# A change to a kernel

A Trainium2 kernel in Tile. Each change is traced through the code before it is run; then its result is given, and at the end why.

## The inputs

From the reference program:

~~~python
D_MODEL = 1024
BATCH = 1
SEQ = 256
DEPTH = 2
MEM_LEN = 256
N_EVEN = (DEPTH + 1) // 2
N_ODD = DEPTH // 2
MIX_WIDTH = D_MODEL
A_WIDTH = MIX_WIDTH // 2
A_CONV = 3
B_WIDTH = MIX_WIDTH - A_WIDTH
POOL_WINDOWS = (2, 4, 8, 16)
B_GROUP = B_WIDTH // len(POOL_WINDOWS)
IN_COLS = 3 * A_WIDTH + B_WIDTH
C_CONV = 31
XATTN_HEADS = 4
XATTN_HEAD_DIM = D_MODEL // XATTN_HEADS
D_FF = ((8 * D_MODEL // 3 + 255) // 256) * 256
N_EXPERTS = 8
TOP_K = 2
D_FF_EXPERT = 7 * D_MODEL // 2
EPS = 1e-6
N_HEADS_GROUP = 4
HEAD_DIM = 64
GROUP_WIDTH = N_HEADS_GROUP * HEAD_DIM
N_GROUPS = 5
MIX_WIDTH_2 = N_GROUPS * GROUP_WIDTH
MLA_Q_RANK = 192
MLA_KV_RANK = 128
MLA_NOPE_DIM = 64
MLA_ROPE_DIM = 32
MLA_QK_DIM = MLA_NOPE_DIM + MLA_ROPE_DIM
DIFF_QK_DIM = HEAD_DIM // 2
ROPE_THETA = 500000.0
ROT_MOBA = HEAD_DIM // 4
ROT_DIFF = DIFF_QK_DIM // 4
POS_OFFSET_MAX = 8192
MOBA_BLOCK = 256
MOBA_TOPK = 3
MOBA_Q_CHUNK = 64
Q_BLOCK = 128
D_FF_2 = ((8 * D_MODEL // 3 + 127) // 128) * 128
def setup_inputs(seed=0):
    out = dict(first_inputs(seed))
    for name, value in second_inputs(seed + 1).items():
        if name != "x":
            out[name + "_2"] = value
    return out
def setup_inputs(seed=0):
    import zlib
    import numpy as np
    out = dict(_drawn_inputs(seed))
    spreads = {}
    factors = {'ev_pool_scale': 3.154,
     'xa_norm': 8.0,
     'xa_norm_mem': 2.717,
     'mem_norm_2': 8.0,
     'mla_cq_norm_2': 8.0,
     'mla_ckv_norm_2': 5.042,
     'mla_q_norm_2': 8.0,
     'mla_k_norm_2': 8.0,
     'fox_q_norm_2': 7.44,
     'fox_k_norm_2': 8.0,
     'moba_q_norm_2': 8.0,
     'moba_k_norm_2': 8.0,
     'diff_q_norm_2': 3.639,
     'diff_k_norm_2': 2.947,
     'mem_q_norm_2': 8.0,
     'mem_k_norm_2': 8.0,
     'ffn_conv_b_2': 4.094}
    for name, (base, spread) in spreads.items():
        noise = np.random.default_rng([zlib.crc32(name.encode()), seed]).standard_normal(out[name].shape)
        drawn = base * np.exp(spread * noise) if base else spread * noise
        out[name] = jnp.asarray(drawn.astype(out[name].dtype))
    for name, factor in factors.items():
        out[name] = (out[name] * factor).astype(out[name].dtype)
    return out
~~~

## The kernel

This version passes the check below. Parts that the changes do not touch are left out, as marked.

~~~python
import math
import numpy as np
import concourse.bass as bass
from concourse import mybir
F32 = mybir.dt.float32
F32R = mybir.dt.float32r
I32 = mybir.dt.int32
U32 = mybir.dt.uint32
AF = mybir.ActivationFunctionType
ALU = mybir.AluOpType
AX = mybir.AxisListType
EPS = 1e-6
S = 256
D = 1024
NE = 8
# ... lines 16 to 22 left out
def _inv_freq(rot):
    e = (-np.arange(0, rot, 2, dtype=np.float32) / np.float32(rot)).astype(np.float64)
    return (500000.0 ** e).astype(np.float32)
INV = np.concatenate([_inv_freq(32), _inv_freq(16), _inv_freq(8)])
def _blocks(w, nw=512):
    k, n = w.shape
    kt = k // 128
    v = w.reshape(kt, 128, n // nw, nw).transpose(2, 0, 1, 3)
    parts = []
    main = kt // 4 * 4
    for j in range(n // nw):
        if main:
            parts.append(v[j, :main].reshape(main // 4, 4, 128, nw).transpose(0, 2, 1, 3).reshape(-1))
        if kt > main:
            parts.append(v[j, main:].transpose(1, 0, 2).reshape(-1))
    return np.concatenate(parts)
class Cols:
    def __init__(self):
        self.at = {}
        self.cols = []
    def add(self, name, v):
        v = np.asarray(v).reshape(-1)
        if v.size % 128:
            pad = np.ones(128 - v.size % 128, v.dtype)
            v = np.concatenate([v, pad])
        v = v.reshape(-1, 128)
        self.at[name] = len(self.cols)
        self.cols.extend(list(v))
    def array(self):
        return np.ascontiguousarray(np.stack(self.cols, axis=1))
class Rows:
    def __init__(self):
        self.at = {}
        self.parts = []
        self.n = 0
    def add(self, name, v):
        v = np.asarray(v).reshape(-1)
        self.at[name] = self.n
# ... lines 61 to 64 left out
def prep(i):
    f = {k: np.asarray(v) for k, v in i.items()}
    a = {}
    tok = lambda t: np.ascontiguousarray(t.reshape(2, 128, D).transpose(1, 0, 2))
# ... lines 69 to 71 left out
    a["pos"] = np.ascontiguousarray(f["positions_2"].reshape(2, 128).T)
    w = f["ev_w_in"][0].reshape(D, 4, 4, 128).transpose(0, 2, 1, 3).reshape(D, 2048)
# ... lines 74 to 79 left out
    w = f["ev_ffn_gu"][0].reshape(D, 2, NF // 2, 256).transpose(0, 2, 1, 3).reshape(D, 2 * DFF)
    a["gu0"] = _blocks(w)
    a["down0"] = _blocks(f["ev_ffn_down"][0])
    w = f["od_pw1_w"][0].reshape(D, 2, 4, 256).transpose(0, 2, 1, 3).reshape(D, 2 * D)
    a["pw1"] = _blocks(w)
    a["pw2"] = _blocks(f["od_pw2_w"][0])
    w = f["od_dw_w"][0].reshape(CW, 8, 128)[:TAPS_PE].transpose(1, 2, 0)
    dg = np.zeros((8, 128, TAPS_PE, 128), w.dtype)
    dg[:, np.arange(128), :, np.arange(128)] = w.transpose(1, 0, 2)
    a["dw_diag"] = dg.reshape(8, 128, TAPS_PE * 128)
    a["router"] = np.ascontiguousarray(f["od_router"][0].reshape(8, 128, NE).transpose(1, 0, 2))
    w = f["od_moe_gu"][0].reshape(NE, 2, 4, 128, 2, 7, 512)
    a["moe_gu"] = np.ascontiguousarray(w.transpose(0, 5, 4, 1, 3, 2, 6)).reshape(-1)
    w = f["od_moe_down"][0].reshape(NE, 7, 4, 128, 2, 512)
    a["moe_down"] = np.ascontiguousarray(w.transpose(0, 4, 1, 3, 2, 5)).reshape(-1)
# ... lines 95 to 102 left out
    uq = f["mla_w_uq_2"].reshape(2, 192, 4, 96)
    uq = np.concatenate([uq[..., :32].reshape(2, 192, 128), uq[..., 32:].reshape(2, 192, 256)], axis=-1)
    a["uq"] = np.ascontiguousarray(uq)
    ukv = f["mla_w_ukv_2"].reshape(2, 128, 4, 128)
    a["ukv"] = np.ascontiguousarray(
        np.concatenate([ukv[..., :64].reshape(2, 128, 256), ukv[..., 64:].reshape(2, 128, 256)], axis=-1))
    a["memkv"] = np.concatenate([_blocks(f["mem_w_kv_2"][l]) for l in range(2)])
    w = f["w_o_2"].reshape(2, 5, 256, D)[:, [3, 4, 0, 1, 2]].reshape(2, 1280, D)
    a["w_o"] = np.concatenate([_blocks(w[l]) for l in range(2)])
    gu = []
    for l in range(2):
        g = f["ffn_w_gate_2"][l].reshape(D, NF // 2, 1, 256)
        u = f["ffn_w_up_2"][l].reshape(D, NF // 2, 1, 256)
        gu.append(_blocks(np.concatenate([g, u], axis=2).reshape(D, 2 * DFF)))
# ... lines 117 to 135 left out
    c.add("ln_g", f["od_ln_g"][0])
    c.add("ln_b", f["od_ln_b"][0])
    one = lambda n: np.ones(n, np.float32)
    for l in range(2):
        c.add(f"cv_w{l}", f["ffn_conv_w_2"][l])
        c.add(f"cv_b{l}", f["ffn_conv_b_2"][l])
        c.add(f"cqn{l}", f["mla_cq_norm_2"][l])
        c.add(f"ckvn{l}", f["mla_ckv_norm_2"][l])
        c.add(f"mla_q{l}", np.concatenate([one(32), f["mla_q_norm_2"][l][32:]]))
        c.add(f"mla_k{l}", np.concatenate([one(32), f["mla_k_norm_2"][l][32:]]))
        c.add(f"fox_q{l}", f["fox_q_norm_2"][l])
        c.add(f"fox_k{l}", f["fox_k_norm_2"][l])
        for t in "qk":
            for n, r, g in (("moba", 16, 2), ("diff", 8, 4), ("mem", 0, 2)):
                g = np.concatenate([one(r), f[f"{n}_{t}_norm_2"][l][r:]])
                m = 128 // g.size
                if t == "k":
                    c.add(f"{n}_k{l}", np.tile(g, m))
                else:
                    c.add(f"{n}_q{l}", np.stack([np.concatenate([g if i == j else 0 * one(g.size) for i in range(m)]) for j in range(m)]))
        c.add(f"sub{l}", np.tile(f["diff_sub_norm_2"][l], 2))
    a["cols"] = c.array()
    w = Rows()
    for l in range(2):
        w.add(f"g_mla{l}", np.tile(f["mla_q_norm_2"][l][:32], 4))
        w.add(f"g_kr{l}", f["mla_k_norm_2"][l][:32])
        w.add(f"g_moba{l}", np.concatenate([np.tile(f["moba_q_norm_2"][l][:16], 4), np.tile(f["moba_k_norm_2"][l][:16], 4)]))
        w.add(f"g_diff{l}", np.concatenate([np.tile(f["diff_q_norm_2"][l][:8], 8), np.tile(f["diff_k_norm_2"][l][:8], 8)]))
        w.add(f"b_f{l}", f["fox_b_f_2"][l])
# ... lines 165 to 170 stand in the diff
    rc = []
    for win in POOL_WINDOWS:
        left = win // 2
        right = win - 1 - left
        n = np.minimum(t + right, S - 1) + 1 - np.maximum(t - left, 0)
        rc.append((1.0 / n.astype(np.float64)).astype(np.float32))
    a["consts"] = np.ascontiguousarray(np.concatenate([
        np.eye(128, dtype=np.float32),
        (p[:, None] <= p[None, :]).astype(np.float32),
        np.broadcast_to(p.astype(np.float32), (128, 128)),
        np.where(p[None, :] <= p[:, None], 0.0, -1e30).astype(np.float32),
        (p[:, None] < p[None, :]).astype(np.float32),
        np.broadcast_to(np.concatenate(rc), (128, 4 * S)),
    ], axis=1))
    return a, c.at, w.at
class Feat:
    def __init__(self, tiles, per=4):
        self.tiles, self.per = tiles, per
    def __getitem__(self, k):
        if isinstance(k, slice):
            t, a = divmod(k.start, self.per)
            return self.tiles[t][:, a:a + k.stop - k.start]
        return self.tiles[k // self.per][:, k % self.per]
    def lhs(self, k, b):
        return self[k][:, b * 128:b * 128 + 128]
class Steps:
    def __init__(self, slack=1.0, ahead=4.0, **stocks):
        self.slack, self.ahead = slack, ahead
        self.t = self.dve = 0.0
        self.events = {}
        self.stocks = {k: [0.0] * n for k, n in stocks.items()}
    def fire(self, event, after=0.0):
        self.events[event] = max(self.t, self.dve) + after * self.slack
    def give(self, stock, after=0.0):
        self.stocks[stock].append(max(self.t, self.dve) + after * self.slack)
    def run(self, *tasks):
        live = [[0.0, None, g] for g in tasks]
        while live:
            best = None
            for x in live:
                at, need, _ = x
                if need and need[0] == "on":
                    if need[1] not in self.events:
                        continue
                    at = max(at, self.events[need[1]])
                elif need:
                    if not self.stocks[need[1]]:
                        continue
                    at = max(at, min(self.stocks[need[1]]))
                if best is None or at < best[0] - 1e-9 and best[0] > self.t:
                    best = (at, x)
                if at <= self.t:
                    break
            assert best, [x[1] for x in live]
            at, x = best
            self.t = max(self.t, at)
# ... lines 227 to 243 left out
class Build:
    CLASSES = (("c16", 16, 28), ("c272", 272, 5), ("c520", 520, 8), ("c4", 1024, 16))
    RAW, WH, WL = 4, 5, 4
    def __init__(self, tc, A, out, cat, rat, dbg=None, stop=None):
        self.tc, self.nc, self.A, self.out = tc, tc.nc, A, out
# ... lines 249 to 266 left out
    def sm(self, dims, name, dt=F32):
        dims = dims if isinstance(dims, tuple) else (dims,)
        n = int(np.prod(dims))
        tag, width, bufs = next(c for c in self.CLASSES if c[1] >= n)
        return self.shaped(self.small.tile([128, width], dt, name=name, tag=tag, bufs=bufs), dims)
    def keep(self, dims, name, dt=F32, bufs=1):
        dims = dims if isinstance(dims, tuple) else (dims,)
        n = int(np.prod(dims))
        return self.shaped(self.cp.tile([128, n], dt, name=name, tag=name, bufs=bufs), dims)
    def part(self, dims, dt=F32):
        dims = dims if isinstance(dims, tuple) else (dims,)
        return self.shaped(self.cp.tile([128, TAPS_PE * 128], dt, name="part", tag="part", bufs=2), dims)
    def feat(self, name, dt=F32, n=2, dims=(4, 256)):
        return Feat([self.sm(dims, name, dt) for _ in range(n)], dims[0])
# ... lines 281 to 283 left out
        return self.shaped(self.ps.tile([128, 512], F32, name="tr", tag="tr", bufs=2), dims)
    def scp(self, *dims):
        return self.shaped(self.ps.tile([128, 512], F32, name="sc", tag="sc", bufs=2), dims)
# ... lines 287 to 289 left out
    def row(self, l, name, n):
        c = self.rat[name + str(l)] % self.nrow
        return self.rows[l][:, c:c + n]
    def mm(self, out, l, r, start, stop):
        self.nc.tensor.matmul(out, lhsT=l, rhs=r, start=start, stop=stop)
    def tp(self, out, in_):
        n = in_.shape[0]
        self.nc.tensor.transpose(out, in_, self.ident[:n, :n])
    def newton(self, y, x, a):
        v = self.nc.vector
        v.tensor_scalar(y.bitcast(I32), x.bitcast(I32), -0.5, 1597463007.0, ALU.mult, ALU.add)
        for _ in range(3):
# ... lines 302 to 309 left out
    def split(self, h, l, src):
        self.nc.scalar.copy(h, src)
        self.nc.vector.tensor_tensor(l, src, h.bitcast(F32), ALU.subtract)
# ... lines 313 to 315 left out
    def plan_weights(self):
# ... lines 317 to 337 left out
        for e in range(NE):
# ... lines 339 to 354 left out
    def wload(self, name, off, nk, nw):
        raw = self.fetched.pop((name, off), None) or self.fetch(name, off, nk, nw)
        out = []
        for k in range(0, nk, 2):
            m = min(2, nk - k)
            h = self.wp.tile([128, 1024], F32R, name="wh", tag="wh", bufs=self.WH)
            l = self.wp.tile([128, 1024], F32R, name="wl", tag="wl", bufs=self.WL)
            self.split(h[:, :m * nw], l[:, :m * nw], raw[k // 2])
            out += [(h[:, i * nw:i * nw + nw], l[:, i * nw:i * nw + nw]) for i in range(m)]
        return out
    def fetch(self, name, off, nk, nw, tiles=None, whole=True):
        n = nk * nw
        src = self.A[name][off:off + 128 * n].rearrange("(p f) -> p f", p=128)
# ... lines 368 to 372 left out
        t = self.wp.tile([128, 2048], F32, name="raw", tag="raw", bufs=self.RAW)
# ... lines 374 to 379 left out
    def ahead(self, name, tiles=None, whole=True, after=0):
# ... lines 381 to 386 left out
    def ts_steps(self, out, xh, xl, name, base, kt, nw=512, nb=2, on=None):
        out += [self.acc()[:, :nw] for _ in range(nb)]
        for i in range(0, kt, 4):
            nk = min(4, kt - i)
            w = self.weights(name, base + i * 128 * nw, nk, nw)
            for k0 in range(0, nk, 2):
# ... lines 393 to 396 left out
                for b in range(nb):
                    for kk in range(k0, min(nk, k0 + 2)):
                        h, l = w[kk]
                        k = i + kk
                        self.mm(out[b], xh(k, b), h, k == 0, False)
                        self.mm(out[b], xl(k, b), h, False, False)
                        self.mm(out[b], xh(k, b), l, False, k == kt - 1)
# ... lines 404 to 407 left out
    def ws_steps(self, out, xh, xl, name, base):
        out += [self.acc(2, 256) for _ in range(2)]
        for i in range(0, 8, 4):
            w = self.weights(name, base + i * 128 * 512, 4, 512)
            for k0 in range(0, 4, 2):
                if i + k0 == 4:
                    self.flush()
                for k in range(i + k0, i + k0 + 2):
                    h, l = w[k % 4]
                    for ct in range(4):
                        o = out[ct // 2][:, ct % 2]
                        hh = h[:, ct * 128:ct * 128 + 128]
                        self.mm(o, hh, xh[k], k == 0 and ct % 2 == 0, False)
                        self.mm(o, hh, xl[k], False, False)
                        self.mm(o, l[:, ct * 128:ct * 128 + 128], xh[k], False, k == 7 and ct % 2 == 1)
# ... lines 423 to 425 left out
    def ts(self, *a, **k):
        out = []
        for _ in self.ts_steps(out, *a, **k):
            pass
        return out
    def ws(self, *a, **k):
        out = []
        for _ in self.ws_steps(out, *a, **k):
            pass
        return out
    def project_steps(self, h, l, name, base, kt, then, scale=None, on=None):
        for n in range(2):
            ps = []
            yield from self.ts_steps(ps, h, l, name, base + n * kt * 128 * 512, kt, on=None if n else on)
            self.add(n, ps, then, scale)
    def add(self, n, ps, then, scale=None):
        for b in range(2):
            r = self.res[b][:, n * 512:n * 512 + 512]
            if scale is None:
                self.nc.vector.tensor_tensor(r, ps[b], r, ALU.add)
            else:
                self.nc.vector.scalar_tensor_tensor(r, ps[b], scale[:, b:b + 1], r, ALU.mult, ALU.add)
        then.half(n)
    def project(self, *a):
        for _ in self.project_steps(*a):
            pass
    def run(self):
        tc = self.tc
        from contextlib import ExitStack
        with ExitStack() as ctx:
            pool = lambda n, **k: ctx.enter_context(tc.tile_pool(name=n, bufs=1, **k))
            self.cp = pool("const")
# ... lines 458 to 463 stand in the diff
            self.flush()
        if name in self.dbg:
            for b in range(2):
                self.nc.gpsimd.dma_start(self.dbg[name][:, b], self.res[b])
        if self.stop == name:
            raise StopIteration
    def program(self):
        try:
            self.setup()
            x = NormT(self, "ev_norm_mix")
            x.half(0)
            self.flush()
            self.warm(4)
            self.later.append(lambda: x.half(1))
            x = self.mixer0(x, NormT(self, "xa_norm0"))
            self.mark("mix0")
            for _ in self.xattn_v_steps(0):
                pass
            x = self.xattn(0, x, NormT(self, "ev_norm_ffn"))
            self.mark("xa0")
            x = self.ffn0(x, NormT(self, "od_norm_mix"))
            self.mark("ffn0")
            x = self.conformer(x, NormT(self, "xa_norm1"))
            self.mark("mix1")
            self.prepare2(0)
            x = self.xattn(1, x, RouterT(self, "od_norm_moe"), self.mem_steps("m1", "mem2", "mem_norm1"))
            self.mark("xa1")
            x = self.moe(x, FinalT(self))
            self.mark("fin")
            for l in range(2):
                x = self.attn2(l, x, NormT(self, f"ffn_norm{l}"))
                self.mark(f"at{l}")
# ... lines 496 to 501 left out
    def setup(self):
        nc, A = self.nc, self.A
        self.res = [self.keep(D, f"res{b}") for b in range(2)]
        cst = self.keep(384, "cst")
        ncol = A["cols"].shape[1]
        self.cols = self.keep(ncol, "cols")
        nc.scalar.dma_start(cst[:, :128], A["consts"][:, :128])
        nc.scalar.dma_start(self.cols[:, :8], A["cols"][:, :8])
        x = lambda n: [nc.sync.dma_start(self.res[b][:, n * 512:n * 512 + 512], A["x"][:, b, n * 512:n * 512 + 512]) for b in range(2)]
# ... lines 511 to 514 left out
        nc.sync.dma_start(self.cols[:, 8:], A["cols"][:, 8:])
        self.ident = cst[:, 0:128]
        self.uincl = cst[:, 128:256]
        self.iota = cst[:, 256:384]
        self.ones = self.keep(128, "ones")
        nc.vector.memset(self.ones, 1.0)
        self.onesr = self.keep(128, "onesr", F32R)
        nc.scalar.copy(self.onesr, self.ones)
        self.identr = self.keep(128, "identr", F32R)
# ... lines 524 to 526 left out
        self.nrow = A["rows"].shape[2]
        self.rows, self.pre2, self.mem2 = {}, {}, {}
    def warm(self, n):
        ps = self.scp(128)
        for _ in range(n):
            self.mm(ps, self.ones, self.ones, True, True)
    def setup_rest(self):
        nc, A = self.nc, self.A
        nc.sync.dma_start(self.cst[:, 128:], A["consts"][:, 128:384])
        raw = self.sm(256, "cst_r")
        nc.sync.dma_start(raw, A["consts"][:, 384:640])
        self.maskr = self.keep(128, "maskr", F32R)
        nc.vector.tensor_copy(self.maskr, raw[:, 0:128])
        self.ustr = self.keep(128, "ustr", F32R)
        nc.vector.tensor_copy(self.ustr, raw[:, 128:256])
    def mixer0(self, x, then):
# ... lines 543 to 545 left out
        nc.sync.dma_start(rc, self.A["consts"][:, 640:].rearrange("p (a b) -> p a b", a=4))
        pw = self.sm((4, 128), "pool_w")
        nc.sync.dma_start(pw, self.A["pool_w"])
        yh = self.feat("yh", F32R)
        yl = self.feat("yl", F32R)
        T = Steps()
# ... lines 552 to 566 left out
        def pool():
            for ct in range(4):
                yield "on", ("p", ct)
                ps = self.scp(S)
                self.mm(ps, pw[:, ct], self.pooled[ct], True, True)
                self.split_gain(yh[4 + ct], yl[4 + ct], ps, self.col("pool_scale", ct))
                T.fire(("y", ct), 1.5)
                yield 0.45, 0.0, 0.4
        T.run(pool(), gemm())
        return then
    def mix_ct(self, ct, ps, R, rc, yh, yl):
# ... lines 578 to 608 left out
        self.split(yh[ct], yl[ct], y)
    def mem_xT(self, src, gain):
        for _ in self.mem_steps("", src, gain):
            pass
        return self.mems[""]
    def mem_load(self, src):
        m = self.wp.tile([128, 2048], F32, name="memt", tag="raw", bufs=self.RAW)
        m = m.rearrange("p (a b) -> p a b", a=2)
        self.nc.sync.dma_start(m, self.A[src])
        return m
    def mem_rstd(self, src, m):
# ... lines 620 to 629 left out
        self.mem_r[src] = self.keep(2, f"{src}_r")
        v.tensor_copy(self.mem_r[src], self.rsqrt(ms, 2))
    def mem_steps(self, key, src, gain):
# ... lines 633 to 646 left out
        for g in range(4):
            tr = self.trp(2, 256)
            for b in range(2):
                for k in range(2):
                    kk = 2 * g + k
                    self.tp(tr[:, k, b * 128:b * 128 + 128], m[:, b, kk * 128:kk * 128 + 128])
# ... lines 653 to 655 left out
    def xattn_k_steps(self, l):
        mh, ml = self.mems[f"x{l}"]
        self.KT = self.feat("KT")
        for j in range(2):
            ps = []
            yield from self.ws_steps(ps, mh, ml, "wkv", (l * 4 + j) * D * 512)
            for q in range(2):
                self.nc.scalar.copy(self.KT[4 * j + 2 * q:4 * j + 2 * q + 2], ps[q])
    def xattn_v_steps(self, l):
        mh, ml = self.mems[f"x{l}"]
        self.V = [self.sm(D, "V") for _ in range(2)]
        for j in range(2):
            ps = []
            yield from self.ts_steps(ps, mh.lhs, ml.lhs, "wkv", (l * 4 + 2 + j) * D * 512, 8)
            for b in range(2):
                self.nc.scalar.copy(self.V[b][:, j * 512:j * 512 + 512], ps[b])
    def xattn(self, l, x, then, extra=None):
# ... lines 673 to 682 left out
        T = Steps(slack=1.7, sc=2, tr=2, acc=1)
        def gemm():
            for j in range(2):
                ps = []
                yield from self.ws_steps(ps, x.h, x.l, "wq", (l * 2 + j) * D * 512)
                for q in range(2):
                    nc.scalar.copy(qT[4 * j + 2 * q:4 * j + 2 * q + 2], ps[q])
                    T.fire(("q", 2 * j + q), 1.0 + q * 0.7)
            yield from self.project_steps(oh.lhs, ol.lhs, "wo", l * D * D, 8, then, on=lambda k: ("on", ("o", k // 2)))
        def head(h):
            yield "on", ("q", h)
            yield "take", "sc"
            sc = self.scp(2, 256)
            for b in range(2):
                for k in range(2):
                    self.mm(sc[:, b], qT.lhs(2 * h + k, b), KT[2 * h + k], k == 0, k == 1)
# ... lines 699 to 713 left out
            for b in range(2):
                for k in range(2):
                    self.tp(tr[:, k, b * 128:b * 128 + 128], p[:, b, k * 128:k * 128 + 128])
            pT = self.sm((2, 256), "at_pT")
            nc.scalar.copy(pT, tr)
# ... lines 719 to 722 left out
            for d in range(2):
                for k in range(2):
                    c = h * 256 + d * 128
                    self.mm(o[:, d], V[k][:, c:c + 128], pT[:, k], k == 0, k == 1)
            self.split(oh[2 * h:2 * h + 2], ol[2 * h:2 * h + 2], o)
# ... lines 728 to 737 left out
    def ffn0(self, x, then):
# ... lines 739 to 741 left out
        for j in range(NF // 2):
# ... lines 743 to 749 left out
            self.split(hh[2 * j:2 * j + 2], hl[2 * j:2 * j + 2], s)
        self.project(hh.lhs, hl.lhs, "down0", 0, NF, then, x.rstd())
        return then
    def conformer(self, x, then):
# ... lines 754 to 757 left out
        nc.sync.dma_start(br, self.A["bigrows"][2:3].to_broadcast([128, D]))
        hc = self.feat("hc")
        T = Steps(sc=2)
# ... lines 761 to 779 left out
        def gemm():
            for j in range(4):
                yield from pw1(j)
                if j < 2:
                    nc.gpsimd.tensor_tensor(self.res[j], self.res[j], br, ALU.add)
# ... lines 785 to 795 left out
        def taps():
            for ct in range(8):
                dg = self.part(TAPS_PE * 128)
                nc.sync.dma_start(dg, self.A["dw_diag"][ct])
                yield "on", ("g", ct)
                yield "take", "sc"
                pe = self.scp(S)
                for i in range(TAPS_PE):
                    self.mm(pe, dg[:, i * 128:i * 128 + 128], ms[ct][:, i:i + S], i == 0, i == TAPS_PE - 1)
# ... lines 805 to 820 left out
        def norm():
            yield "on", ("c", 6)
            mp = self.trp(S)
            for ct in range(8):
                yield "on", ("c", ct)
                self.mm(mp, self.ones, hc[ct], ct == 0, ct == 7)
                yield 0.43, 0.0, 0
            mean = self.sm(S, "cf_mean")
            nc.scalar.activation(mean, mp, AF.Copy, scale=1.0 / D)
            vp = self.trp(S)
            for c in range(0, 8, 4):
                sq = []
                for ct in range(c, c + 4):
                    v.tensor_tensor(hc[ct], hc[ct], mean, ALU.subtract)
                    sq.append(self.sm(S, "cf_sq"))
                    nc.scalar.activation(sq[-1], hc[ct], AF.Square)
                yield 0.0, 1.6, 0.0
                for ct in range(c, c + 4):
                    self.mm(vp, self.ones, sq[ct - c], ct == 0, ct == 7)
                yield 1.7, 0.0, 0.0
            var = self.sm(S, "cf_var")
            v.tensor_scalar(var, vp, 1.0 / D, EPS, ALU.mult, ALU.add)
            rs = self.sm(S, "cf_rs")
            self.newton(rs, var, self.sm(S, "cf_na"))
            yield 0.0, 6.0, 0.0
            for ct in range(8):
                y = self.sm(S, "cf_y")
                v.tensor_tensor(y, hc[ct], rs, ALU.mult)
                nc.scalar.activation(y, y, AF.Silu, bias=self.col("ln_b", ct), scale=self.col("ln_g", ct))
                self.split(yh[ct], yl[ct], y)
                T.fire(("y", ct), 2.0)
                yield 0.0, 0.8, 0.72
        yh = self.feat("yh", F32R)
        yl = self.feat("yl", F32R)
        T.run(conv(), norm(), taps(), mem(), self.mem_kv(0, T), gemm())
        return then
    def moe(self, x, then):
# ... lines 858 to 871 stand in the diff
                    self.mm(lps[:, b], x.h.lhs(k, b), x.router[:, k], k == 0, k == 7)
            lg = self.sm((2, NE), "mo_lg")
            v.tensor_copy(lg, lps)
            mx = self.sm((2, 8), "mo_mx")
            ix = self.sm((2, 8), "mo_ix", U32)
            for b in range(2):
                v.max(mx[:, b], lg[:, b])
            for b in range(2):
                v.max_index(ix[:, b], mx[:, b], lg[:, b])
            ixf = self.sm((2, 8), "mo_ixf")
            v.tensor_copy(ixf, ix)
            o0 = self.sm((2, NE), "mo_o0")
            o1 = self.sm((2, NE), "mo_o1")
            for o, i in ((o0, 0), (o1, 1)):
                v.tensor_tensor(o, self.iota[:, :NE].unsqueeze(1).to_broadcast([128, 2, NE]), ixf[:, :, i:i + 1].to_broadcast([128, 2, NE]), ALU.is_equal)
            maskr = self.sm((2, NE), "mo_mr", F32R)
            v.tensor_tensor(maskr, o0, o1, ALU.add)
            v.tensor_tensor(mask, o0, o1, ALU.add)
            yield 1.7, 4.0, 0.0
            pp = self.scp(3, NE)
            self.mm(pp[:, 0], self.ustr, maskr[:, 0], True, True)
            for i, t in ((1, self.ustr), (2, self.onesr)):
                self.mm(pp[:, i], self.onesr, maskr[:, 0], True, False)
                self.mm(pp[:, i], t, maskr[:, 1], False, True)
# ... lines 896 to 902 stand in the diff
            nc.scalar.activation(w[:, 1], w[:, 0], AF.Exp)
            v.tensor_scalar(w[:, 0], w[:, 1], 1.0, None, ALU.add)
            v.reciprocal(w[:, 2], w[:, 0])
            v.tensor_tensor(w[:, 3], w[:, 1], w[:, 2], ALU.mult)
# ... lines 907 to 913 stand in the diff
        v.tensor_scalar(iota2, self.iota, 128.0, None, ALU.add)
        ci = self.sm(1, "gate", I32)
        v.tensor_copy(ci, cmax)
        most = nc.values_load(ci[0:1, 0:1], min_val=0, max_val=S)
        with self.tc.If(most > 128):
            for e in range(NE):
                self.expert_rest(e, iota2)
            v.tensor_copy(self.iota, self.iota)
            v.tensor_copy(comb, comb)
        for _ in range(2):
            self.ahead("moe_gu", [self.sm(D, "ahead") for _ in range(2)], after=54)
        rest = self.mem_kv(1, T)
        for e in range(NE):
            self.expert(e, rest, then=then if e == NE - 1 else None)
        self.flush()
        then.rstd()
        return then
# ... lines 931 to 937 stand in the diff
        tr = self.trp(256)
        for b in range(2):
# ... lines 940 to 954 stand in the diff
            for k in range(kt):
                w = self.sm(512, "w_rest")
                u = self.A[name][base + k // 4 * 4 * 128 * 512:][:4 * 128 * 512].rearrange("(p k n) -> p k n", p=128, k=4)
                nc.sync.dma_start(w, u[:, k % 4])
                self.mm(ps, x(k), w, k == 0, k == kt - 1)
            return ps
        hid = self.feat("mo_h2", F32, 4, (8, 128))
        base = e * D * 2 * DFE
        for j in range(7):
            pg = product(lambda k: g[:, k], "moe_gu", base + 2 * j * D * 512, 8)
            pu = product(lambda k: g[:, k], "moe_gu", base + (2 * j + 1) * D * 512, 8)
            s = self.sm(512, "ff_s")
            nc.scalar.activation(s, pg, AF.Silu, scale=rws)
            v.scalar_tensor_tensor(s, pu, rws, s, ALU.mult, ALU.mult)
            tr = self.trp(4, 128)
            for k in range(4):
                self.tp(tr[:, k], s[:, k * 128:k * 128 + 128])
            v.tensor_copy(hid[4 * j:4 * j + 4], tr)
        for n in range(2):
            py = product(lambda k: hid[k], "moe_down", e * DFE * D + n * DFE * 512, DFE // 128)
            y = self.sm(512, "mo_y2")
            v.tensor_scalar(y, py, cws, None, ALU.mult)
            for b in range(2):
                po = self.scp(512)
                self.mm(po, PT[:, b * 128:b * 128 + 128], y, True, True)
# ... lines 980 to 1024 stand in the diff
        hl = self.feat("mhl", F32R, 4, (8, 128))
        base = e * D * 2 * DFE
# ... lines 1027 to 1034 stand in the diff
            v.scalar_tensor_tensor(s, pu, rws, s, ALU.mult, ALU.mult)
            tr = self.trp(4, 128)
            for k in range(4):
                self.tp(tr[:, k], s[:, k * 128:k * 128 + 128])
            self.split(hh[4 * j:4 * j + 4], hl[4 * j:4 * j + 4], tr)
        xh = lambda k, b: hh[k]
        xl = lambda k, b: hl[k]
        base = e * DFE * D
        for n in range(2):
            py, = self.ts(xh, xl, "moe_down", base + n * DFE * 512, DFE // 128, nb=1)
            yh = self.sm(512, "mo_yh", F32R)
            yl = self.sm(512, "mo_yl", F32R)
            self.split_gain(yh, yl, py, cws)
            for b in range(2):
                po = self.scp(512)
                self.mm(po, PT[:, b * 128:b * 128 + 128], yh, True, False)
                self.mm(po, PT[:, b * 128:b * 128 + 128], yl, False, True)
                r = self.res[b][:, n * 512:n * 512 + 512]
                v.tensor_tensor(r, po, r, ALU.add)
            if then:
                then.half(n)
    def angles(self):
        nc = self.nc
        v = nc.vector
        pi = self.sm(2, "pos_i", I32)
        nc.sync.dma_start(pi, self.A["pos"])
        pf = self.sm(2, "pos_f")
        v.tensor_copy(pf, pi)
        ang = self.sm((2, 28), "ang")
        for b in range(2):
            v.tensor_scalar(ang[:, b], self.row(0, "inv", 28), pf[:, b:b + 1], None, ALU.mult)
# ... lines 1066 to 1071 left out
        c3 = float(np.float32(2 * math.pi - c1 - c2))
# ... lines 1073 to 1076 left out
        self.sin = self.keep((2, 28), "sin")
        self.cos = self.keep((2, 28), "cos")
# ... lines 1079 to 1082 left out
    def prepare2(self, l):
        nc = self.nc
        v = nc.vector
        A = self.A
        n = self.nrow - 128
        self.rows[l] = self.sm(n, "rows")
        nc.sync.dma_start(self.rows[l], A["rows"][l, :, :n].to_broadcast([128, n]))
        lr = self.sm((2, 2, 32), "lam_r")
        nc.sync.dma_start(lr, A["rows"][l, :, n:].to_broadcast([128, 128]))
# ... lines 1092 to 1094 left out
        for name, n, r, f in (("mla", 4, 32, 0), ("kr", 1, 32, 0), ("moba", 8, 16, 16), ("diff", 16, 8, 24)):
            C = self.keep((2, n * r), f"tc_{name}")
            Sn = self.keep((2, n * r), f"ts_{name}")
            gr = self.row(l, "g_" + name, n * r).rearrange("p (a b) -> p a b", b=r // 2)
# ... lines 1099 to 1103 left out
        uq = self.keep((2, 384), "uq")
        nc.sync.dma_start(uq[:, 0], A["uq"][l, :128])
        nc.sync.dma_start(uq[:64, 1], A["uq"][l, 128:])
        ukv = self.keep(512, "ukv")
        nc.sync.dma_start(ukv, A["ukv"][l])
# ... lines 1109 to 1114 left out
        lam = self.keep(1, f"lam{l}")
        v.tensor_tensor(lam, ls[:, 0:1], ls[:, 1:2], ALU.subtract)
        v.tensor_scalar(lam, lam, -1.0, -lam_init, ALU.mult, ALU.add)
        sub = self.keep(1, f"subg{l}")
        v.tensor_scalar(sub, self.col(f"sub{l}"), 1.0 - lam_init, None, ALU.mult)
        bf = self.keep(4, f"b_f{l}")
        v.tensor_copy(bf, self.row(l, "b_f", 4))
# ... lines 1122 to 1129 left out
    def mem_kv(self, l, T):
# ... lines 1131 to 1133 left out
        kT = self.keep((2, S), f"me_kT{l}")
        va = self.keep((2, 256), f"me_va{l}")
        k = self.keep((2, 256), "me_k")
        for b in range(2):
            nc.scalar.copy(k[:, b], ps[b][:, :256])
            nc.scalar.copy(va[:, b], ps[b][:, 256:])
# ... lines 1140 to 1144 left out
        tr = self.trp(4, 128)
        for b in range(2):
            for g in range(2):
                self.tp(tr[:, 2 * g + b], k[:, b, 128 * g:128 * g + 128])
# ... lines 1149 to 1193 left out
    def attn2(self, l, x, then):
# ... lines 1195 to 1202 left out
        T = Steps(ahead=2.0, acc=2, sc=2, tr=2)
        vt = [self.part((2, 2, 256)) for _ in range(2)]
# ... lines 1205 to 1213 left out
        def gemm():
            ps = []
            yield from self.ts_steps(ps, xh, xl, "w_in_a", l * D * 356, 8, nw=356)
            E["a"] = [self.sm(356, "ml_c") for _ in range(2)]
# ... lines 1218 to 1243 left out
            for n in range(2):
# ... lines 1245 to 1247 left out
                ps = [self.acc() for _ in range(2)]
# ... lines 1249 to 1263 left out
        def wo(ps, w, i, k0):
            h, lo = mixed[order[k0 // 2]]
            for b in range(2):
                for j in range(2):
                    wh, wl = w[k0 - i + j]
                    self.mm(ps[b], h[:, j, bsl[b]], wh, k0 + j == 0, False)
                    self.mm(ps[b], lo[:, j, bsl[b]], wh, False, False)
                    self.mm(ps[b], h[:, j, bsl[b]], wl, False, k0 + j == 9)
        def latent():
# ... lines 1273 to 1279 left out
            cT = [self.sm((3, 128), "ml_cT") for _ in range(2)]
            for b in range(2):
# ... lines 1282 to 1284 left out
                self.tp(tr[:, 0], c[:, 0:128])
                self.tp(tr[:64, 1], c[:, 128:192])
                self.tp(tr[:, 2], c[:, 192:320])
# ... lines 1288 to 1294 left out
            qkr = [self.sm(640, "ml_qkr") for _ in range(2)]
            krs = [self.sm((1, 32), "ml_kr") for _ in range(2)]
            for b in range(2):
# ... lines 1298 to 1302 left out
                self.mm(pq, cT[b][:, 0], pre["uq"][:, 0], True, False)
                self.mm(pq, cT[b][:64, 1], pre["uq"][:64, 1], False, True)
                pk = self.acc(512)
                self.mm(pk, cT[b][:, 2], pre["ukv"], True, True)
# ... lines 1307 to 1314 left out
            qk = [self.sm((8, 96), "ml_qk") for _ in range(2)]
# ... lines 1316 to 1328 left out
            for b in range(2):
# ... lines 1330 to 1336 left out
                for t in range(2):
                    yield "take", "tr"
                    tr = self.trp(4, 128)
                    for h in range(4):
                        self.tp(tr[:96, h], q[:, 4 * t + h])
# ... lines 1342 to 1350 left out
        def decay():
# ... lines 1352 to 1363 left out
            dp = self.scp(2, 4)
            self.mm(dp[:, 0], self.uincl, lf[:, 0], True, True)
            self.mm(dp[:, 1], self.ones, lf[:, 0], True, False)
            self.mm(dp[:, 1], self.uincl, lf[:, 1], False, True)
# ... lines 1368 to 1372 left out
        def forget():
# ... lines 1374 to 1378 left out
            for b in range(2):
# ... lines 1380 to 1386 left out
                for t in range(2):
                    yield "take", "tr"
                    tr = self.trp(4, 128)
                    for h in range(4):
                        self.tp(tr[:66, h], q[:, 4 * t + h])
# ... lines 1392 to 1400 left out
        def block():
# ... lines 1402 to 1406 left out
            for b in range(2):
# ... lines 1408 to 1412 left out
                for g in range(4):
                    self.tp(tr[:, g], cc[:, b, 128 * g:128 * g + 128])
# ... lines 1415 to 1419 left out
        def differ():
# ... lines 1421 to 1425 left out
            for b in range(2):
# ... lines 1427 to 1431 left out
                for g in range(4):
                    self.tp(tr[:, g], cd[:, b, 128 * g:128 * g + 128])
# ... lines 1434 to 1442 left out
        def memory():
# ... lines 1444 to 1452 left out
            for b in range(2):
                for g in range(2):
                    self.tp(tr[:, g, bsl[b]], ce[:, b, 128 * g:128 * g + 128])
# ... lines 1456 to 1463 left out
        def unit(a, i, b, hs, scale, causal):
# ... lines 1465 to 1468 left out
            sc = self.scp(n, kl)
            for j, h in enumerate(hs):
                q, k = E["q" + a](h, b)
                self.mm(sc[:, j], q, k[:, :kl], j == 0, j == n - 1 and not causal)
            if causal:
                self.mm(sc[:, :, kl - 128:], self.identr, self.maskr.unsqueeze(1).to_broadcast([128, n, 128]), False, True)
# ... lines 1475 to 1486 left out
            for j in range(n):
                for k in range(nk):
                    self.tp(tr[:, j * nk + k], p[:, j, k * 128:k * 128 + 128])
            pT = self.sm((4, 128), "at_pT")
            self.flip ^= 1
            if self.flip:
                nc.scalar.copy(pT, tr)
# ... lines 1494 to 1505 left out
            for j, h in enumerate(hs):
                o = pvs[a, i][:, b, h % 4 * 64:h % 4 * 64 + 64]
                for k in range(nk):
                    self.mm(o, pT[:, j * nk + k], vs(k, h % 4), k == 0, k == nk - 1)
# ... lines 1510 to 1522 left out
        def mix(a, o, gain=None):
            yield "take", "tr"
            tr = self.trp(2, 256)
            for b in range(2):
                for k in range(2):
                    self.tp(tr[:, k, bsl[b]], o[:, b, k * 128:k * 128 + 128])
            h, lo = self.sm((2, 256), "at_oh", F32R), self.sm((2, 256), "at_ol", F32R)
            mixed[a] = h, lo
            if gain is None:
                self.split(h, lo, tr)
# ... lines 1533 to 1563 left out
    def ffn2(self, l, x, then):
# ... lines 1565 to 1568 left out
        for j in range(NF // 2):
# ... lines 1570 to 1581 left out
            self.split(hh[2 * j:2 * j + 2], hl[2 * j:2 * j + 2], s)
        self.project(hh.lhs, hl.lhs, "down2", l * DFF * D, NF, then, x.rstd())
        return then
class NormT:
# ... lines 1586 to 1589 left out
    def half(self, n):
# ... lines 1591 to 1597 left out
        for b in range(2):
            q = k.sm(512, "nt_sq")
            nc.scalar.activation(q, k.res[b][:, n * 512:n * 512 + 512], AF.Square, accum_out=self.ss[:, n, b:b + 1])
# ... lines 1601 to 1603 left out
    def group(self, g, gain):
        k = self.k
        tr = k.trp(2, 256)
        for b in range(2):
            for j in range(2):
                kk = 2 * g + j
                k.tp(tr[:, j, b * 128:b * 128 + 128], k.res[b][:, kk * 128:kk * 128 + 128])
# ... lines 1611 to 1617 left out
        if self.r is None:
            k = self.k
            v = k.nc.vector
            ms = k.sm(2, "nt_ms")
            v.tensor_tensor(ms, self.ss[:, 0], self.ss[:, 1], ALU.add)
            v.tensor_scalar(ms, ms, 1.0 / D, None, ALU.mult)
            self.r = k.rsqrt(ms, 2)
        return self.r
    def settle(self):
        pass
    def bcast(self):
        k = self.k
        r = self.rstd()
        ps = k.scp(S)
        for b in range(2):
            dg = k.sm(128, "nt_dg")
            k.nc.vector.tensor_scalar(dg, k.ident, r[:, b:b + 1], None, ALU.mult)
            k.mm(ps[:, b * 128:b * 128 + 128], k.ones, dg, True, True)
        R = k.sm(S, "nt_R")
        k.nc.scalar.copy(R, ps)
        return R
class RouterT(NormT):
    def __init__(self, k, gain):
        super().__init__(k, gain, whole=True)
    def half(self, n):
        k = self.k
        nc = k.nc
        if self.ss is None:
            self.row = k.sm(D, "brow")
# ... lines 1647 to 1660 stand in the diff
    def half(self, n):
        k = self.k
        nc = k.nc
        v = nc.vector
        if self.ss is None:
            self.ss = k.sm((2, 2, 2), "nt_ss")
            self.h = k.feat("xh", F32R)
            self.l = k.feat("xl", F32R)
            self.row = k.sm(D, "brow")
            nc.sync.dma_start(self.row, k.A["bigrows"][0:1].to_broadcast([128, D]))
            self.g = k.sm(8, "nt_g")
            v.tensor_tensor(self.g, k.col("final_norm", 0, 8), k.col("attn_norm0", 0, 8), ALU.mult)
        k.later += [lambda b=b: self.square(n, b) for b in range(2)]
        self.transpose(n, lambda kk: self.g[:, kk:kk + 1])
        k.later += [lambda b=b: self.gained(n, b) for b in range(2)]
    def square(self, n, b):
        k = self.k
        c = slice(n * 512, n * 512 + 512)
        k.nc.scalar.activation(k.sm(512, "nt_sq"), k.res[b][:, c], AF.Square, accum_out=self.ss[:, 0, n, b:b + 1])
    def gained(self, n, b):
        k = self.k
        c = slice(n * 512, n * 512 + 512)
        r = k.res[b][:, c]
        k.nc.gpsimd.tensor_tensor(r, r, self.row[:, c], ALU.mult)
        k.nc.scalar.activation(k.sm(512, "nt_sq"), r, AF.Square, accum_out=self.ss[:, 1, n, b:b + 1])
    def rstd(self):
        if self.r is None:
            k = self.k
            v = k.nc.vector
# ... lines 1690 to 1696 left out
            self.first, self.r = f[:, 0], f[:, 1]
        return self.r
    def settle(self):
        k = self.k
        for b in range(2):
            k.nc.scalar.activation(k.res[b], k.res[b], AF.Copy, scale=self.first[:, b:b + 1])
class Out:
    def __init__(self, k):
        self.k = k
    def half(self, n):
# ... lines 1707 to 1710 left out
        for b in range(2):
            k.nc.sync.dma_start(o[:, b, n * 512:n * 512 + 512], k.res[b][:, n * 512:n * 512 + 512])
def kernel(**inputs):
# ... lines 1714 to 1719 left out
    for name, v in a.items():
        arrays[f"in_{name}_dram"] = v
        aps[name] = nc.dram_tensor(f"in_{name}_dram", v.shape, mybir.dt.from_np(v.dtype), kind="ExternalInput").ap()
# ... lines 1723 to 1727 left out
~~~

## The check

Each version is built for the chip and then run in the instruction-level simulator with its race detector on. The run must end, and the outputs must be finite and agree with the reference within bounds. A version can fail by a data race, a semaphore race, a deadlock, NaN or inf, wrong values, a read of memory that it has not written, or a refusal by the build. The simulator fills memory that was never written with NaN and refuses most reads of bytes that still belong to an earlier tile. Tile gives a tile its slot at its first write; tiles of one tag take their slots in the order in which the code first writes them, while other ready work may be reordered; a deadlock over slots is found when the kernel is built.

## Change 1, to the kernel above

~~~diff
--- before.py
+++ after.py
@@ -165,6 +165,7 @@
         w.add(f"inv{l}", INV)
         w.add(f"lam{l}", f["diff_lambda_2"][l])
     a["rows"] = w.array().reshape(2, 1, -1)
+    a["token"] = np.arange(S, dtype=np.float32).reshape(2, 128).T.copy()
     a["bigrows"] = np.ascontiguousarray(np.stack([f["final_norm"], f["od_norm_moe"][0], f["od_pw2_b"][0]]))
     p = np.arange(128)
     t = np.arange(S)
@@ -458,6 +459,7 @@
             self.small = pool("small")
             self.wp = pool("w")
             self.ps = pool("ps", space=bass.MemoryType.PSUM)
+            self.dram = pool("dram", space=bass.MemoryType.DRAM)
             self.program()
     def mark(self, name):
         if name in self.dbg or self.stop == name:
@@ -858,14 +860,15 @@
         nc = self.nc
         v = nc.vector
         self.flush()
-        comb = self.sm((2, NE + 1), "comb")
+        comb = self.sm((2, NE + 2), "comb")
         mask = self.sm((2, NE), "mask")
         pos = self.sm((2, NE), "mo_pos")
         cmax = self.sm(1, "mo_cm")
-        self.moe_state = (x.th, x.tl, comb, mask, pos)
+        self.moe_state = (x.t, x.rows, comb, mask, pos)
         T = Steps()
         def router():
             r = x.rstd()
+            nc.sync.dma_start(comb[:, :, NE + 1], self.A["token"])
             lps = self.scp(2, NE)
             for b in range(2):
                 for k in range(8):
@@ -896,7 +899,7 @@
             v.tensor_copy(pos, pp[:, :2])
             v.tensor_reduce(cmax, pp[:, 2], AX.X, ALU.max)
             yield 0.6, 0.8, 0.0
-            yield from self.gather_steps(0, self.iota)
+            self.pick(0)
             w = self.sm((4, 2), "mo_w")
             v.tensor_tensor(w[:, 0], mx[:, :, 1], mx[:, :, 0], ALU.subtract)
             v.tensor_tensor(w[:, 0], w[:, 0], r, ALU.mult)
@@ -907,7 +910,9 @@
             for b in range(2):
                 v.tensor_scalar(o0[:, b], o0[:, b], w[:, 2, b:b + 1], None, ALU.mult)
                 v.scalar_tensor_tensor(comb[:, b, :NE], o1[:, b], w[:, 3, b:b + 1], o0[:, b], ALU.mult, ALU.add)
-                v.tensor_copy(comb[:, b, NE:], r[:, b:b + 1])
+                v.tensor_copy(comb[:, b, NE:NE + 1], r[:, b:b + 1])
+            self.gathered = self.slots(0)
+            yield from self.gather_steps(self.gathered)
         T.fire(("m", 1))
         T.run(router(), self.memkv_steps(1, T))
         iota2 = self.sm(128, "iota2")
@@ -931,7 +936,7 @@
     def expert_rest(self, e, iota2):
         nc = self.nc
         v = nc.vector
-        th, tl, comb, mask, pos = self.moe_state
+        t, _, comb, mask, pos = self.moe_state
         P = self.sm((2, 128), "mo_P2")
         for b in range(2):
             v.tensor_scalar(P[:, b], iota2, pos[:, b, e:e + 1], mask[:, b, e:e + 1], ALU.is_equal, ALU.mult)
@@ -940,15 +945,14 @@
             self.tp(tr[:, b * 128:b * 128 + 128], P[:, b])
         PT = self.sm(S, "mo_PT2")
         nc.scalar.copy(PT, tr)
-        cws, rws = self.slot_factors(e, P, comb)
+        cws, rws, _ = self.slot_factors(e, P, comb)
         g = self.sm((8, 128), "mo_g2")
         for q in range(2):
             tr = self.trp(4, 128)
             for k in range(4):
                 c = (4 * q + k) * 128
                 for b in range(2):
-                    self.mm(tr[:, k], th[b].bitcast(F32)[:, c:c + 128], P[:, b], b == 0, False)
-                    self.mm(tr[:, k], tl[b].bitcast(F32)[:, c:c + 128], P[:, b], False, b == 1)
+                    self.mm(tr[:, k], t[b][:, c:c + 128], P[:, b], b == 0, b == 1)
             v.tensor_copy(g[:, 4 * q:4 * q + 4], tr)
         def product(x, name, base, kt):
             ps = self.acc(512)
@@ -980,45 +984,54 @@
                 r = self.res[b][:, n * 512:n * 512 + 512]
                 v.tensor_tensor(r, po, r, ALU.add)
     def slot_factors(self, e, P, comb):
-        cw = self.scp(NE + 1)
+        cw = self.scp(NE + 2)
         for b in range(2):
             self.mm(cw, P[:, b], comb[:, b], b == 0, b == 1)
         f = self.sm(2, "mo_cw")
         self.nc.vector.tensor_copy(f[:, 0:1], cw[:, e:e + 1])
-        self.nc.vector.tensor_copy(f[:, 1:2], cw[:, NE:])
-        return f[:, 0:1], f[:, 1:2]
-    def gather_steps(self, e, iota):
+        self.nc.vector.tensor_copy(f[:, 1:2], cw[:, NE:NE + 1])
+        return f[:, 0:1], f[:, 1:2], cw[:, NE + 1:]
+    def pick(self, e):
         v = self.nc.vector
-        th, tl, comb, mask, pos = self.moe_state
-        P = self.keep((2, 128), "mo_P", F32R, 2)
+        _, _, _, mask, pos = self.moe_state
+        P = self.keep((2, 128), "mo_P", F32, 2)
         for b in range(2):
-            v.tensor_scalar(P[:, b], iota, pos[:, b, e:e + 1], mask[:, b, e:e + 1], ALU.is_equal, ALU.mult)
-        yield 0.0, 0.3, 0.5
-        Pf = P.bitcast(F32)
-        gh, gl = (self.part((8, 128), F32R) if e == 0 else self.sm((8, 128), "mo_g", F32R) for _ in range(2))
+            v.tensor_scalar(P[:, b], self.iota, pos[:, b, e:e + 1], mask[:, b, e:e + 1], ALU.is_equal, ALU.mult)
+        self.picked = P
+    def slots(self, e):
+        nc = self.nc
+        _, rows, comb, _, _ = self.moe_state
+        P = self.picked
+        cws, rws, at = self.slot_factors(e, P, comb)
+        ix = self.sm(1, "mo_ix", I32)
+        nc.vector.tensor_copy(ix, at)
+        tr = self.scp(256)
+        for b in range(2):
+            self.tp(tr[:, b * 128:b * 128 + 128], P[:, b])
+        PT = self.keep(S, "mo_PT", F32R, 2)
+        nc.scalar.copy(PT, tr)
+        got = self.sm(D, "mo_got")
+        nc.gpsimd.indirect_dma_start(got, None, rows, bass.IndirectOffsetOnAxis(ap=ix.bitcast(U32), axis=0))
+        return got, PT, cws, rws
+    def gather_steps(self, slots):
+        got, PT, cws, rws = slots
+        yield 0.6, 3.0, 0.5
+        gh, gl = (self.sm((8, 128), "mo_g", F32R) for _ in range(2))
         for q in range(2):
             tr = self.trp(4, 128)
             for k in range(4):
                 c = (4 * q + k) * 128
-                for b in range(2):
-                    self.mm(tr[:, k], th[b][:, c:c + 128], P[:, b], b == 0, False)
-                    self.mm(tr[:, k], tl[b][:, c:c + 128], P[:, b], False, b == 1)
+                self.tp(tr[:, k], got[:, c:c + 128])
             self.split(gh[:, 4 * q:4 * q + 4], gl[:, 4 * q:4 * q + 4], tr)
-            yield 1.7, 0.5, 0.6
-        tr = self.scp(256)
-        for b in range(2):
-            self.tp(tr[:, b * 128:b * 128 + 128], Pf[:, b])
-        PT = self.keep(S, "mo_PT", F32R, 2)
-        self.nc.scalar.copy(PT, tr)
-        self.gathered = gh, gl, PT, Pf
-        yield 0.2, 0.0, 0.2
+            yield 0.4, 0.5, 0.6
+        self.gathered = gh, gl, PT, cws, rws
     def expert(self, e, rest, then=None):
         nc = self.nc
         v = nc.vector
         if e:
-            for _ in self.gather_steps(e, self.iota):
+            for _ in self.gather_steps(self.next_slots):
                 pass
-        gh, gl, PT, Pf = self.gathered
+        gh, gl, PT, cws, rws = self.gathered
         xh = lambda k, b: gh[:, k]
         xl = lambda k, b: gl[:, k]
         hh = self.feat("mhh", F32R, 4, (8, 128))
@@ -1027,8 +1040,10 @@
         for j in range(7):
             next(rest, None)
             pg, = self.ts(xh, xl, "moe_gu", base + 2 * j * D * 512, 8, nb=1)
-            if j == 0:
-                cws, rws = self.slot_factors(e, Pf, self.moe_state[2])
+            if e < NE - 1 and j == 2:
+                self.pick(e + 1)
+            if e < NE - 1 and j == 4:
+                self.next_slots = self.slots(e + 1)
             pu, = self.ts(xh, xl, "moe_gu", base + (2 * j + 1) * D * 512, 8, nb=1)
             s = self.sm(512, "ff_s")
             nc.scalar.activation(s, pg, AF.Silu, scale=rws)
@@ -1647,14 +1662,13 @@
             nc.sync.dma_start(self.row, k.A["bigrows"][1:2].to_broadcast([128, D]))
             self.router = k.sm((8, NE), "router")
             nc.sync.dma_start(self.router, k.A["router"])
-            self.th = [k.sm(D, "mo_h", F32R) for _ in range(2)]
-            self.tl = [k.sm(D, "mo_l", F32R) for _ in range(2)]
+            self.t = [k.sm(D, "mo_x") for _ in range(2)]
+            self.rows = k.dram.tile([S, D], F32, name="mo_rows")
         super().half(n)
         c = slice(n * 512, n * 512 + 512)
         for b in range(2):
-            xn = k.sm(512, "mo_x")
-            nc.vector.tensor_tensor(xn, k.res[b][:, c], self.row[:, c], ALU.mult)
-            k.split(self.th[b][:, c], self.tl[b][:, c], xn)
+            nc.vector.tensor_tensor(self.t[b][:, c], k.res[b][:, c], self.row[:, c], ALU.mult)
+            nc.scalar.dma_start(self.rows[b * 128:b * 128 + 128, c], self.t[b][:, c])
 class FinalT(NormT):
     def __init__(self, k):
         super().__init__(k, None)
~~~

### Trace

1. The hunks, in order.
- `prep`: new input `token`, [128, 2] float32, where `token[p, b] = b*128 + p`.
- `run`: a DRAM pool, held as `self.dram`.
- `moe` head: `comb` grows from (2, 9) to (2, 10); `moe_state` becomes `(x.t, x.rows, comb, mask, pos)`; a sync DMA fills column 9.
- Router middle and tail: `pick(0)` replaces the first gather, and `slots(0)` plus `gather_steps` follow once `comb` is full.
- `expert_rest`: one fp32 matmul of `t` per half replaces the `th`/`tl` pair; the third result of `slot_factors` is ignored.
- `slot_factors`, `pick`, `slots`, `gather_steps`: tags `mo_P` (F32, 2 bufs), `mo_PT`, c16 for `ix` and `f`, c4 for `got` and `mo_g`, PSUM `sc` and `tr`; an indirect DMA on the gpsimd queue.
- `expert`: `pick(e + 1)` at j = 2 and `slots(e + 1)` at j = 4.
- `RouterT.half`: `t` is two c4 tiles, `mo_rows` is a [256, 1024] DRAM tile, written by ACT-queue DMAs.

2. Is `token` a usable input? `kernel` declares a DRAM tensor for every item of `a`, so `self.A["token"]` exists. `.T.copy()` is C-ordered, giving a contiguous [128, 2]. The destination `comb[:, :, NE + 1]` is [128, 2] with element step 10, and dim 0 is still the partition. The Trainium skill's DMA page says a non-contiguous last dim lowers to one descriptor per element, which is a cost. With 128 partitions, k = 16 and each engine gets about 16 data descriptors, far from 65,535. Shapes agree.

3. Who writes each column of `comb` before the first matmul on it? Columns 0..7 come from `scalar_tensor_tensor(comb[:, b, :NE], ...)`, column 8 from `tensor_copy(comb[:, b, NE:NE + 1], r[...])`, and column 9 from the DMA. `self.gathered = self.slots(0)` comes after the `for b` loop. Tile sees the DMA write and the PE read on the same tile and inserts the wait. The old tail slice `NE:` would have covered column 9 too, but it was narrowed. No column stays NaN. Size (2, 10) is 20 elements, and (2, 9) was 18, so both fall in class c272: no class changes.

4. Is the index exact and in bounds? For slot s, `cw[s, 9] = sum over b, p of P[p, b, s] * token[p, b]`. Chunk 0 positions come from the strict triangle `ustr`. Chunk 1 positions come from `onesr` on chunk 0 plus `ustr` on chunk 1. So positions among masked tokens of one expert are 0, 1, 2, ... without repeats, and each column of P holds at most one 1.
Examples: the first routed token being 3 gives index 3; a last one at b = 1, p = 127 gives 255; an empty slot gives 0. All lie in 0..255 for 256 rows. The operands are F32 on both sides, and a single product with 1.0 plus zeros is exact. `tensor_copy(ix, at)` is a VectorE read of PSUM into a 4-byte SBUF integer, with one PSUM operand: legal.

5. What happens in empty slots, which formerly gathered zeros? They now hold row 0. Their `rws` is 0, because P's column is zero. Then `activation(s, pg, AF.Silu, scale=rws)` yields 0, and `scalar_tensor_tensor(s, pu, rws, s, ...)` yields 0. `cws` is 0 and the PT row is zero as well. `pg` is finite, so 0 times it is 0. Tokens at position 128 or above match no iota value and go to `expert_rest` as before.

6. Is `mo_rows` fully written and ordered before the gather? `half(0)` and `half(1)` each write b = 0 and 1: rows 0..127 and 128..255, columns 0..511 then 512..1023. That covers all 256 × 1024. The writes run on the ACT queue and the read on gpsimd. The DMA page warns that queues do not order DMAs and that the completion semaphore must be awaited. `rows` is a tile of a pool, so Tile tracks the read-after-write and emits that wait; all four writes precede the read in code. Nothing rewrites the tile later, so experts 1..7 read stable bytes, even while `res` is being updated.

7. Does `got` agree with the old gather? `t = res * row`, the value formerly split into `th` + `tl`. `got[s, :]` is the token's row; `self.tp(tr[:, k], got[:, c:c + 128])` gives [feature, slot], the same layout as the old `th^T P`. Eight transposes fill two `tr` tiles of four 128-column pieces, 512 fp32, one bank each. `split` writes F32R `gh` through ScalarE and `gl` through VectorE, as its signature needs. `PT` is taken from the F32 `P` with the F32 identity, so the types match.

8. Do the generator and state hand-offs line up? e = 0: the router leaves a 5-tuple in `self.gathered`, and `expert(0)` unpacks five. At j = 2 `self.picked` is P for expert 1; at j = 4 `next_slots` is the 4-tuple that `gather_steps` unpacks. e = 3 repeats this. e = 7 has `e < NE - 1` false, consumes the slots made at e = 6 and makes none. `cws, rws` stay bound to expert e, because `slots(e + 1)` only sets `self.next_slots`.

9. Can the slots deadlock?
- `mo_P`, 2 bufs: P(e + 1) is written at j = 2 while P(e) was last read in `slots(e)`.
- `mo_PT`, 2 bufs: PT(e) lives to the end of expert e and PT(e + 1) takes the other slot; PT(e + 2) waits only on expert e.
- PSUM `sc`, 2 bufs: `cw` is released after the copies to `f` and `ix`, and neither needs `tr`.
- c4, 16 bufs, middle expert: `mhh` 4, `mhl` 4, `mo_g` 2 and the next `got` 1 make 11.
- Expert 0 adds up to 4 `ahead` tiles, making 15; these leave as their weights are split.
- Expert 7 holds 8 hidden tiles plus FinalT's `xh` 2, `xl` 2 and `brow` 1, which is 13, with no next `got`.
- Inside the `If`: `t` 2, `mo_g` 2, `mo_g2` 1, `hid` 4 make 9.

RouterT's own long-lived tiles fall from 4 to 2. Users in the unprinted lines are not counted, but no cycle shows.

10. Is the `If` path consistent? It reads `t[b]`, `P`, `comb`, `pos` and `mask`, all written before it. The group per `tr[:, k]` is now start at b = 0 and stop at b = 1, two matmuls back to back, so no other group's start clears its bits midway. `_` discards `rows` and `at` harmlessly.

11. Is the indirect DMA well formed? Its form is `(out, out_offset, in_, in_offset)`, issued on gpsimd, where the Trainium skill places indirect DMAs. `ix` is [128, 1], one offset per partition; `got` is [128, 1024] in SBUF, and `rows` has 1024 elements per row. The cast F32 to F32 is none. Repeated source indices (the zeros) are reads, and a source may repeat. Whether the builder accepts the bare tile `rows` without a slice rests on the builder; `mem_load` calls `rearrange` on a bare tile, so tiles do act like access patterns.

12. Weighing: no printed line yields a fault. The riskiest new access is the gather from `mo_rows` with computed `ix`. It is closed by the four full-coverage writes under Tile's tracking and by the one-hot P, which keeps the index in 0..255. What remains is builder acceptance of that call, and c4 users in left-out lines. The forecast is a pass.

Verdict before the run: it passes the check (chance of passing: 82 in 100).

### Result

The version deadlocked.

~~~text
DeadlockException: Deadlock detected!
Tile uq_21866 (needed by I-21867, InstDMACopy from kernel.py::1120) is waiting for a slot of tag 'uq' (without tag= or offset=, a tile's tag is its name) of pool 'const' (bufs=1); all of that tag's slots are held by uq_5624.
Tile ukv_21869 (needed by I-21870, InstDMACopy from kernel.py::1123) is waiting for a slot of tag 'ukv' (without tag= or offset=, a tile's tag is its name) of pool 'const' (bufs=1); all of that tag's slots are held by ukv_5627.
Tile wh_11637 (needed by I-11639, InstTensorCopy from kernel.py::312) is waiting for a slot of tag 'wh' (without tag= or offset=, a tile's tag is its name) of pool 'w' (bufs=5); all of that tag's slots are held by wh_11611, wh_11615, wh_11633, wh_6386, wh_6390.
Tile wl_11634 (needed by I-11636, InstTensorTensor from kernel.py::313) is waiting for a slot of tag 'wl' (without tag= or offset=, a tile's tag is its name) of pool 'w' (bufs=4); all of that tag's slots are held by wl_11612, wl_11616, wl_6387, wl_6391.
Tile raw_11738 (needed by I-11739, InstDMACopy from kernel.py::376) is waiting for a slot of tag 'raw' (without tag= or offset=, a tile's tag is its name) of pool 'w' (bufs=4); all of that tag's slots are held by raw_11631, raw_11654, raw_11676, raw_11716.
Tile mo_g2_6500 (needed by I-6485, BassTileConditionalBlock from kernel.py::923) is waiting for a slot of tag 'c4' of pool 'small' (bufs=16); only 4 of that tag's slots are held (by mo_g_6451, mo_g_6452, mo_x_6121, mo_x_6122), but this control-flow block can't start until as many are free as its body uses.
If the tiles on a line above must be live at the same time, raise bufs= for their tag or give some of them another tag.
  line 1738, in kernel: with tile.TileContext(nc) as tc:
~~~

## Trying a fix

The root is the line for mo_g2_6500: conditional block I-6485 wants more of c4's 16 slots than the 12 that mo_g_6451, mo_g_6452, mo_x_6121 and mo_x_6122 leave. `moe` gathers expert 0 before `with self.tc.If(most > 128)`, but its `mo_g` pair is read by `expert(0)` after it, so neither side can yield. The body's eight experts each make one `mo_g2` and four `mo_h2` tiles; its scheduled use likely reaches the 14 slots left beside the two `mo_x` that it reads. Before, `mo_h` and `mo_l` occupied four, and `gather_steps` put expert 0's pair in `part`. The change dropped that branch. The uq, ukv, wh, wl and raw lines are likely followers. A repair must keep that pair out of c4; restoring `part` needs no new buffer.

~~~diff
--- before.py
+++ after.py
@@ -913,5 +913,5 @@
                 v.tensor_copy(comb[:, b, NE:NE + 1], r[:, b:b + 1])
             self.gathered = self.slots(0)
-            yield from self.gather_steps(self.gathered)
+            yield from self.gather_steps(self.gathered, True)
         T.fire(("m", 1))
         T.run(router(), self.memkv_steps(1, T))
@@ -1014,8 +1014,8 @@
         nc.gpsimd.indirect_dma_start(got, None, rows, bass.IndirectOffsetOnAxis(ap=ix.bitcast(U32), axis=0))
         return got, PT, cws, rws
-    def gather_steps(self, slots):
+    def gather_steps(self, slots, first=False):
         got, PT, cws, rws = slots
         yield 0.6, 3.0, 0.5
-        gh, gl = (self.sm((8, 128), "mo_g", F32R) for _ in range(2))
+        gh, gl = (self.part((8, 128), F32R) if first else self.sm((8, 128), "mo_g", F32R) for _ in range(2))
         for q in range(2):
             tr = self.trp(4, 128)
~~~

Only the two `mo_x` tiles, which the body reads, then stay in c4 across the block, leaving 14 slots. The `part` tag has exactly two buffers of sufficient width, as the passing version used them; the conformer's are done and `vt` comes after expert 0. Space totals do not grow. Left are a body that wants even more than 14, c16 tiles now live across the block, and a hidden fault in the indirect DMA or later slots. A pass is likely. Chance of passing: 82 in 100.

The patched version passed the check.

The pass confirms that moving expert 0's pair to `part` cures the fault; this version was not run on a chip. It does not confirm that the body uses 14 slots, a guess about Tile's planning. "A repair must keep that pair out of c4" is too strong: gathering for expert 0 after the `If` was untried. It adds no order that the first kernel lacked and gives up only that pair's c4 placement.

## Why change 1 failed

The deciding rule comes from the message: Tile starts an `If` only when as many slots of a tag are free as its body uses, less those already held by tiles that the body reads. A tile written before the block and read after it therefore cannot free its slot in time if that read has to follow the block, as here.

Before the change, all the long-lived c4 tiles at that point, the `th` and `tl` pairs, were read by the body itself, and `if e == 0` kept the gathered pair in another tag. Those four also left 12 slots, and that kernel passed, so the number of free slots alone does not decide. The body's need is likely planned up to what the tiles that it reads leave: 12 then, 14 now, and the two `mo_g` take two of the 14. The message shows only that the need is above 12.

On a chip. The build stops while the instructions are being ordered, so no program exists and nothing reaches a chip.

The trace in hindsight. Step 9 failed: "Inside the `If`: `t` 2, `mo_g` 2, `mo_g2` 1, `hid` 4 make 9", with "no cycle shows" as its close. It counted one trip of `for e in range(NE)` and assumed that the block takes slots one by one, as straight code does. Tile schedules an `If` as a discrete unit, and its eight trips make 40 c4 tiles in all. The tag has only 16 slots, so 40 is not its need, but it is more than enough to fill every slot left to it.

Step 9 also noted that RouterT's long-lived tiles fall from 4 to 2. It listed the two `mo_g` as held during the block, but did not see that they take the place of two tiles that the body reads, without being read in it.

No step examined the removed choice `self.part((8, 128), F32R) if e == 0 else self.sm(...)`. Step 1 listed `mo_g` under c4 without saying that expert 0's pair had moved there. Step 12's pass rested on this count.

Step 10 slips in saying that the `P` read in the `If` path is written before it: `expert_rest` makes its own `P`, named `mo_P2`, inside the block. That does no harm. The patched version passed with the gather, the index and the hand-offs of steps 2 to 8 and 11 unchanged.

To carry over. When a change moves tiles that are written before a Tile `If` and read after it into a tag the body also uses, compare the slots that the block must have free with what the crossing tiles leave. Look at all unrolled trips of the body: the need can be larger than one trip's count.
